# A change to a kernel

A Trainium2 kernel in Tile. Each change is traced through the code before it is run; then its result is given, and at the end why.

## The inputs

From the reference program:

~~~python
D_MODEL = 1024
BATCH = 1
SEQ = 512
DEPTH = 1
D_MIX = D_MODEL
MLA_HEADS = 4
QK_NOPE_DIM = 128
QK_ROPE_DIM = 64
QK_HEAD_DIM = QK_NOPE_DIM + QK_ROPE_DIM
V_HEAD_DIM = 128
Q_LORA_RANK = 256
KV_LORA_RANK = 128
ROPE_THETA = 10000.0
ATTN_Q_BLOCK = 128
MLA_WIDTH = MLA_HEADS * V_HEAD_DIM
SG_HEADS = 4
SG_HEAD_DIM = 128
SG_WIDTH = SG_HEADS * SG_HEAD_DIM
SG_CHUNK = 128
IN_COLS = Q_LORA_RANK + KV_LORA_RANK + QK_ROPE_DIM + 2 * SG_WIDTH
PEER_HEADS = 8
PEER_N_KEYS = 128
PEER_N_EXPERTS = PEER_N_KEYS * PEER_N_KEYS
PEER_TOPK = 16
PEER_QUERY_DIM = 256
PEER_HALF_DIM = PEER_QUERY_DIM // 2
PEER_TOKEN_BLOCK = 128
N_MOD = 6
EPS = 1e-6
kernel_name = "hymba_mla_gmlp_peer_adaln_encoder"
_drawn_inputs = setup_inputs
def setup_inputs(seed: int = 0) -> dict:
    key = jax.random.key(seed)
    ks = jax.random.split(key, 26)
    nrm = lambda k, shape, s: jax.random.normal(k, shape, jnp.float32) * s
    gain = lambda k, shape: 1.0 + 0.02 * jax.random.normal(k, shape, jnp.float32)
    L = DEPTH
    positions = (jnp.arange(SEQ, dtype=jnp.int32)[None, :]
                 + jax.random.randint(ks[2], (BATCH, 1), 0, 1024, dtype=jnp.int32))
    return {
        "x": nrm(ks[0], (BATCH, SEQ, D_MODEL), 1.0),
        "c": nrm(ks[1], (BATCH, D_MODEL), 1.0),
        "positions": positions,
        "w_ada": nrm(ks[3], (L, D_MODEL, N_MOD * D_MODEL), 0.5 * D_MODEL ** -0.5),
        "b_ada": nrm(ks[4], (L, N_MOD * D_MODEL), 0.02),
        "g_norm1": gain(ks[5], (L, D_MODEL)),
        "w_in": nrm(ks[6], (L, D_MODEL, IN_COLS), D_MODEL ** -0.5),
        "g_q_a": gain(ks[7], (L, Q_LORA_RANK)),
        "w_uq": nrm(ks[8], (L, Q_LORA_RANK, MLA_HEADS * QK_HEAD_DIM), Q_LORA_RANK ** -0.5),
        "g_kv_a": gain(ks[9], (L, KV_LORA_RANK)),
        "w_ukv": nrm(ks[10], (L, KV_LORA_RANK, MLA_HEADS * (QK_NOPE_DIM + V_HEAD_DIM)), KV_LORA_RANK ** -0.5),
        "g_sg": gain(ks[11], (L, SG_WIDTH)),
        "w_sg": nrm(ks[12], (L, SG_HEADS, SG_CHUNK, SG_CHUNK), SG_CHUNK ** -0.5),
        "b_sg": 1.0 + nrm(ks[13], (L, SG_HEADS, SG_CHUNK), 0.1),
        "g_attn_out": gain(ks[14], (L, MLA_WIDTH)),
        "g_sg_out": gain(ks[15], (L, SG_WIDTH)),
        "w_o": nrm(ks[16], (L, D_MIX, D_MODEL), D_MIX ** -0.5),
        "g_norm2": gain(ks[17], (L, D_MODEL)),
        "w_peer_q": nrm(ks[18], (L, D_MODEL, PEER_HEADS * PEER_QUERY_DIM), D_MODEL ** -0.5),
        "peer_keys": nrm(ks[19], (L, PEER_HEADS, 2, PEER_N_KEYS, PEER_HALF_DIM), PEER_HALF_DIM ** -0.5),
        "peer_u": nrm(ks[20], (L, PEER_N_EXPERTS, D_MODEL), D_MODEL ** -0.5),
        "peer_v": nrm(ks[21], (L, PEER_N_EXPERTS, D_MODEL), PEER_HEADS ** -0.5),
        "g_final": gain(ks[22], (D_MODEL,)),
    }
def setup_inputs(seed=0):
    import zlib
    import numpy as np
    out = dict(_drawn_inputs(seed))
    spreads = {}
    factors = {'g_norm1': 7.572,
     'g_q_a': 8.0,
     'g_kv_a': 8.0,
     'g_sg': 142.685,
     'b_sg': 29.864,
     'g_attn_out': 21.407,
     'g_sg_out': 51.919,
     'g_norm2': 26.112,
     'g_final': 23.003}
    for name, (base, spread) in spreads.items():
        noise = np.random.default_rng([zlib.crc32(name.encode()), seed]).standard_normal(out[name].shape)
        drawn = base * np.exp(spread * noise) if base else spread * noise
        out[name] = __import__('jax').numpy.asarray(drawn.astype(out[name].dtype))
    for name, factor in factors.items():
        out[name] = (out[name] * factor).astype(out[name].dtype)
    return out
~~~

## The kernel

This version passes the check below.

~~~python
from contextlib import ExitStack
import numpy as np
import concourse.bass as bass
import concourse.tile as tile
from concourse import mybir
from concourse._compat import with_exitstack
F32 = mybir.dt.float32
F32R = mybir.dt.float32r
BF16 = mybir.dt.bfloat16
I32 = mybir.dt.int32
U32 = mybir.dt.uint32
AF = mybir.ActivationFunctionType
ALU = mybir.AluOpType
AX = mybir.AxisListType
PSUM = bass.MemoryType.PSUM
P = 128
D = 1024
T = 512
NB = 4
KD = 8
H = 4
PH = 8
K = 16
NS = PH * K
ND = 3
TD = ND * P
GB = 3
NE = 128
AHEAD = 30
AHEAD_Q = 14
GE = 4
TC = 32
NTC = TD // TC
STAIR = ((0, 1, 16, 0), (1, 3, 8, 16), (4, 4, 4, 40), (8, 8, 1, 56))
NC = 64
SCALE = 192.0 ** -0.5
EPS = 1e-6
NEG = -3.0e38
TWO_PI = 6.283185307179586
MAGIC = 12582912.0
C1 = 6.28125
C2 = float(np.float32(TWO_PI - 6.28125))
C3 = float(np.float32(TWO_PI - 6.28125 - float(np.float32(TWO_PI - 6.28125))))
HALF_PI = 1.5707963267948966
PI_LO = 3.1415925
@with_exitstack
def tile_kernel(ctx: ExitStack, tc: tile.TileContext, a: dict, out: bass.AP):
    nc = tc.nc
    ctx.enter_context(nc.allow_low_precision("float32 products as sums of exact float32r parts"))
    def pool(st, name, side=None, space=None):
        kw = {} if space is None else {"space": space}
        return st.enter_context(tc.tile_pool(name=name, bufs=1, side=side, reuse_waits="tile", **kw))
    cp = pool(ctx, "const")
    def const(name, shape, src=None, q=None):
        t = cp.tile(shape, F32, name=name)
        if src is not None:
            (q or nc.gpsimd).dma_start(t, src)
        return t
    def split_into(hi, lo, src, eng=None):
        nc.scalar.copy(hi, src)
        (eng or nc.vector).tensor_sub(lo, src, hi.bitcast(F32))
    def mm3(o, l, r, first, last):
        (lh, ll), (rh, rl) = l, r
        nc.tensor.matmul(o, lhsT=lh, rhs=rh, start=first, stop=False)
        nc.tensor.matmul(o, lhsT=lh, rhs=rl, start=False, stop=False)
        nc.tensor.matmul(o, lhsT=ll, rhs=rh, start=False, stop=last)
    ct = const("ct", [P, KD], a["cT"], nc.sync)
    ident = const("ident_s", [P, P], a["ident"])
    iota = const("iota_s", [P, P], a["iota"])
    bada = const("bada_s", [P, 48], a["b_adaT"])
    g1c = const("g1c", [P, KD], a["g1T"])
    g2c = const("g2c", [P, KD], a["g2T"])
    cqg = const("cqg", [P, 3], a["glatT"])
    bsg = const("bsg_s", [P, H], a["bsgT"])
    freq = const("freq_s", [P, 2], a["freq"])
    ones = const("ones", [P, P])
    nc.gpsimd.memset(ones, 1.0)
    nhalf = const("nhalf", [P, 8])
    nc.gpsimd.memset(nhalf, -0.5)
    halfpi = const("halfpi", [P, 1])
    nc.gpsimd.memset(halfpi, HALF_PI)
    csil = const("csil", [P, KD])
    nc.scalar.activation(csil, ct, AF.Silu)
    gate2 = const("gate2", [P, D])
    x2d = tc.dram_tile([T, D], F32, name="x2d")
    gd = tc.dram_tile([NE // GE, P, NTC, GE, TC], F32, name="gd")
    def rstd_of(ss, n, tag):
        w = ss.shape[-1]
        ms = cp.tile([P, w], F32, name=f"{tag}_ms", tag="rs_ms", bufs=2)
        nc.vector.tensor_scalar(ms, ss, 1.0 / n, EPS, op0=ALU.mult, op1=ALU.add)
        r = cp.tile([P, w], F32, name=f"{tag}_r", tag="rs_r", bufs=6)
        nc.gpsimd.tensor_tensor(r, ms, nhalf[:, :w], op=ALU.pow)
        return r
    right = ExitStack()
    with ExitStack() as fr:
        ps = pool(fr, "ps", space=PSUM)
        B = pool(fr, "B")
        def acc_ps(name):
            return ps.tile([P, 512], F32, name=name, tag="acc", bufs=4)
        def tr_ps(name):
            return ps.tile([P, 512], F32, name=name, tag="tr", bufs=2)
        xs = []
        for b in range(NB):
            t = B.tile([P, D], F32, name=f"x{b}", tag=f"y{b}")
            nc.scalar.dma_start(t, a["x"][b * P:(b + 1) * P, :])
            xs.append(t)
        def mod_group(g):
            acc = B.tile([P, D], F32, name=f"macc{g}", tag="macc")
            for c in range(KD):
                if g < 2:
                    w = M0.tile([P, D], F32, name=f"wada{g}_{c}", tag="wada0", bufs=10)
                    q = nc.sync
                else:
                    w = B.tile([P, D], F32, name=f"wada{g}_{c}", tag="wada", bufs=3)
                    q = nc.gpsimd
                q.dma_start(w, a["w_ada"][c * P:(c + 1) * P, g * D:(g + 1) * D])
                if c == 0:
                    nc.vector.tensor_scalar_mul(acc, w, csil[:, 0:1])
                else:
                    nc.vector.scalar_tensor_tensor(acc, w, csil[:, c:c + 1], acc,
                                                   op0=ALU.mult, op1=ALU.add)
            return acc
        def mod_cols(g):
            acc = mod_group(g)
            p = ps.tile([P, 512], F32, name=f"mcol{g}", tag="mod", bufs=1)
            for j in range(KD):
                nc.tensor.matmul(p[:, j:j + 1], lhsT=acc[:, j * P:(j + 1) * P],
                                 rhs=ones[:, 0:1], start=True, stop=True)
            m = cp.tile([P, KD], F32, name=f"mcolb{g}")
            nc.vector.tensor_add(m, p[:, :KD], bada[:, g * KD:(g + 1) * KD])
            return m
        def mod_scale(g, gcol):
            m = mod_cols(g)
            nc.vector.scalar_tensor_tensor(m, m, 1.0, gcol, op0=ALU.add, op1=ALU.mult)
            return m
        def mod_row(g, row):
            nc.gpsimd.dma_start(row, a["b_ada"][:, g * D:(g + 1) * D].partition_broadcast(P))
            acc = mod_group(g)
            for hf in range(2):
                p = ps.tile([P, 512], F32, name=f"mrow{g}_{hf}", tag="mod", bufs=1)
                sl = slice(hf * 512, (hf + 1) * 512)
                nc.tensor.matmul(p, lhsT=ones, rhs=acc[:, sl], start=True, stop=True)
                nc.vector.tensor_add(row[:, sl], row[:, sl], p)
        def sumsq(src, dst, name):
            w = src.shape[-1]
            sq = B.tile([P, D], BF16, name=name, tag="sq", bufs=1)
            nc.scalar.activation(sq[:, :w], src, AF.Square, accum_out=dst)
        def affine(j, t, p, scol, shcol):
            if j % 2:
                nc.scalar.activation(t, p, AF.Identity, scale=scol[:, j:j + 1], bias=shcol[:, j:j + 1])
            else:
                nc.vector.tensor_scalar(t, p, scol[:, j:j + 1], shcol[:, j:j + 1], op0=ALU.mult, op1=ALU.add)
        def normed_T(src, scol, shcol, dhi, dlo, tag, post=None):
            ss = cp.tile([P, NB], F32, name=f"ss_{tag}")
            for b in range(NB):
                sumsq(src[b], ss[:, b:b + 1], f"sq_{tag}{b}")
            r = rstd_of(ss, D, tag)
            for b in range(NB):
                nc.vector.tensor_scalar_mul(src[b], src[b], r[:, b:b + 1])
            for j in range(KD):
                p = (tr_ps if j % 3 == 2 else acc_ps)(f"trx_{tag}{j}")
                for b in range(NB):
                    nc.tensor.transpose(p[:, b * P:(b + 1) * P], src[b][:, j * P:(j + 1) * P], ident)
                t = B.tile([P, T], F32, name=f"nt_{tag}{j}", tag="nt", bufs=2)
                affine(j, t, p, scol, shcol)
                split_into(dhi[:, j, :], dlo[:, j, :], t)
                if post is not None:
                    post(j, t)
        def load_w(name, src, c0, w):
            res = []
            for kh in range(2):
                raw = B.tile([P, 4, 512], F32, name=f"{name}{kh}r", tag="wr", bufs=2)
                nc.sync.dma_start(
                    raw[:, :, :w],
                    src[kh * 512:(kh + 1) * 512, c0:c0 + w].rearrange("(c p) n -> p c n", p=P))
                hi = B.tile([P, 4, 512], F32R, name=f"{name}{kh}h", tag="wh", bufs=2)
                lo = B.tile([P, 4, 512], F32R, name=f"{name}{kh}l", tag="wl", bufs=2)
                split_into(hi[:, :, :w], lo[:, :, :w], raw[:, :, :w])
                res.append((hi, lo))
            return res
        def proj(name, w, actT, evac):
            pss = [acc_ps(f"{name}{b}") for b in range(NB)]
            for kh in range(2):
                hi, lo = w[kh]
                for b in range(NB):
                    for c in range(4):
                        j = kh * 4 + c
                        bs = slice(b * P, (b + 1) * P)
                        mm3(pss[b], (actT[0][:, j, bs], actT[1][:, j, bs]), (hi[:, c, :], lo[:, c, :]),
                            j == 0, j == KD - 1)
            for b in range(NB):
                evac(b, pss[b])
        m0_st = ExitStack()
        M0 = pool(m0_st, "M0", side="right")
        s1 = mod_scale(1, g1c)
        sh1 = mod_cols(0)
        hT = [B.tile([P, KD, T], F32R, name=f"hT{i}", tag=f"hT{i}") for i in range(2)]
        normed_T(xs, s1, sh1, hT[0], hT[1], "n1")
        m0_st.close()
        qkv_st = ExitStack()
        Q = pool(qkv_st, "QKV", side="right")
        qnh, qnl = [Q.tile([P, H, T], F32R, name=f"qn{i}") for i in "hl"]
        knh, knl = [Q.tile([P, H, T], F32R, name=f"kn{i}") for i in "hl"]
        vv = Q.tile([P, NB, 512], F32, name="vv")
        kr = Q.tile([P, T], F32, name="kr")
        qr = [Q.tile([P, T], F32, name=f"qr{i}") for i in range(2)]
        with ExitStack() as s1st:
            S = pool(s1st, "S1")
            lat = S.tile([P, NB, 384], F32, name="lat")
            lss = S.tile([P, 2, NB], F32, name="lss")
            perm = S.tile([P, P], F32, name="perm_s")
            nc.gpsimd.dma_start(perm, a["perm"])
            wuq = S.tile([P, 2, 768], F32, name="wuq_s")
            wukv = S.tile([P, 1024], F32, name="wukv_s")
            posi = S.tile([P, T], I32, name="posi", tag="t0")
            nc.gpsimd.dma_start(posi, a["positions"].partition_broadcast(P))
            ang = S.tile([P, T], F32, name="ang", tag="t1")
            nc.vector.tensor_copy(ang, posi)
            nc.vector.tensor_scalar_mul(ang, ang, freq[:, 0:1])
            rn = S.tile([P, T], F32, name="rn", tag="t2")
            nc.vector.tensor_scalar(rn, ang, 1.0 / TWO_PI, MAGIC, op0=ALU.mult, op1=ALU.add)
            nc.vector.tensor_scalar_add(rn, rn, -MAGIC)
            for cst in (C1, C2, C3):
                nc.vector.scalar_tensor_tensor(ang, rn, -cst, ang, op0=ALU.mult, op1=ALU.add)
            nc.vector.tensor_scalar(ang, ang, PI_LO, -PI_LO, op0=ALU.min, op1=ALU.max)
            sin = S.tile([P, T], F32, name="sin")
            cos = S.tile([P, T], F32, name="cos")
            nc.scalar.activation(rn, ang, AF.Abs)
            nc.scalar.activation(sin, ang, AF.Sin, scale=freq[:, 1:2])
            nc.scalar.activation(cos, rn, AF.Sin, scale=-1.0, bias=halfpi[:, 0:1])
            def rope_from(p, o, name):
                raw = S.tile([P, T], F32, name=f"{name}_raw", tag="t1")
                nc.scalar.copy(raw, p)
                sw = tr_ps(f"{name}_sw")
                nc.tensor.matmul(sw, lhsT=perm, rhs=raw, start=True, stop=True)
                t = S.tile([P, T], F32, name=f"{name}_t", tag="t2")
                nc.vector.tensor_mul(t, sw, sin)
                nc.vector.tensor_mul(o, raw, cos)
                nc.vector.tensor_add(o, o, t)
            wl = load_w("wl", a["w_in"], 0, 512)
            nc.sync.dma_start(wuq, a["w_uq"].rearrange("(c p) n -> p c n", p=P))
            nc.sync.dma_start(wukv, a["w_ukv"])
            pss = [acc_ps(f"lat{b}") for b in range(NB)]
            pk = ps.tile([P, 512], F32, name="krp", tag="oacc", bufs=1)
            for kh in range(2):
                hi, lo = wl[kh]
                for b in range(NB):
                    for c in range(4):
                        j = kh * 4 + c
                        bs = slice(b * P, (b + 1) * P)
                        mm3(pss[b][:, :384], (hT[0][:, j, bs], hT[1][:, j, bs]),
                            (hi[:, c, :384], lo[:, c, :384]), j == 0, j == KD - 1)
                for c in range(4):
                    j = kh * 4 + c
                    mm3(pk, (hi[:, c, 384:], lo[:, c, 384:]), (hT[0][:, j, :], hT[1][:, j, :]),
                        j == 0, j == KD - 1)
            for b in range(NB):
                p = pss[b]
                sumsq(p[:, :256], lss[:, 0, b:b + 1], f"sql{b}")
                sumsq(p[:, 256:384], lss[:, 1, b:b + 1], f"sqk{b}")
                nc.vector.tensor_copy(lat[:, b, :], p[:, :384])
            rope_from(pk, kr, "kr")
            rq = rstd_of(lss[:, 0, :], 256, "rq")
            rkv = rstd_of(lss[:, 1, :], 128, "rkv")
            cT = S.tile([P, 3, T], F32, name="cT_s")
            for b in range(NB):
                nc.vector.tensor_scalar_mul(lat[:, b, :256], lat[:, b, :256], rq[:, b:b + 1])
                nc.vector.tensor_scalar_mul(lat[:, b, 256:], lat[:, b, 256:], rkv[:, b:b + 1])
            for j in range(3):
                p = tr_ps(f"trl{j}")
                for b in range(NB):
                    nc.tensor.transpose(p[:, b * P:(b + 1) * P], lat[:, b, j * P:(j + 1) * P], ident)
                nc.scalar.activation(cT[:, j, :], p, AF.Copy, scale=cqg[:, j:j + 1])
            for i in range(2):
                p = acc_ps(f"qr{i}")
                for c in range(2):
                    nc.tensor.matmul(p, lhsT=wuq[:, c, 512 + i * P:512 + (i + 1) * P], rhs=cT[:, c, :],
                                     start=c == 0, stop=c == 1)
                rope_from(p, qr[i], f"qr{i}")
            for h in range(H):
                p = acc_ps(f"qn{h}")
                for c in range(2):
                    nc.tensor.matmul(p, lhsT=wuq[:, c, h * P:(h + 1) * P], rhs=cT[:, c, :],
                                     start=c == 0, stop=c == 1)
                split_into(qnh[:, h, :], qnl[:, h, :], p)
                p = acc_ps(f"kn{h}")
                nc.tensor.matmul(p, lhsT=wukv[:, h * P:(h + 1) * P], rhs=cT[:, 2, :], start=True, stop=True)
                split_into(knh[:, h, :], knl[:, h, :], p)
            for b in range(NB):
                p = acc_ps(f"v{b}")
                nc.tensor.matmul(p, lhsT=cT[:, 2, b * P:(b + 1) * P], rhs=wukv[:, 512:], start=True, stop=True)
                nc.scalar.copy(vv[:, b, :], p)
        S = pool(fr, "S2")
        gsg = S.tile([P, 512], F32, name="gsg_s")
        nc.gpsimd.dma_start(gsg, a["g_sg"].partition_broadcast(P))
        wsg = S.tile([P, H, P], F32, name="wsg_s")
        nc.gpsimd.dma_start(wsg, a["w_sgT"])
        yss = cp.tile([P, 2, NB], F32, name="yss")
        vss = cp.tile([P, NB], F32, name="vss")
        yn = [B.tile([P, D], F32, name=f"yn{b}", tag=f"y{b}") for b in range(NB)]
        gate1 = S.tile([P, D], F32, name="gate1")
        go = S.tile([P, D], F32, name="go_s")
        nc.gpsimd.dma_start(go, a["g_out"].partition_broadcast(P))
        wv = load_w("wv", a["w_in"], 1024, 512)
        def evac_v(b, p):
            nc.scalar.activation(yn[b][:, :512], p, AF.Gelu)
            sumsq(yn[b][:, :512], vss[:, b:b + 1], f"sqv{b}")
        proj("vp", wv, hT, evac_v)
        mod_row(2, gate1)
        sh2 = mod_cols(3)
        s2 = mod_scale(4, g2c)
        mod_row(5, gate2)
        wu = load_w("wu", a["w_in"], 512, 512)
        proj("up", wu, hT, lambda b, p: nc.scalar.activation(yn[b][:, 512:], p, AF.Gelu))
        rv = rstd_of(vss, 512, "rv")
        vns = {}
        def vnorm(b):
            vns[b] = S.tile([P, 512], F32, name=f"vn{b}", tag="vn", bufs=2)
            nc.vector.scalar_tensor_tensor(vns[b], yn[b][:, :512], rv[:, b:b + 1], gsg,
                                           op0=ALU.mult, op1=ALU.mult)
        def mix(b):
            vn = vns.pop(b)
            p = acc_ps(f"mix{b}")
            for h in range(H):
                nc.tensor.matmul(p[:, h * P:(h + 1) * P], lhsT=wsg[:, h, :],
                                 rhs=vn[:, h * P:(h + 1) * P], start=True, stop=True)
            for h in range(H):
                o = yn[b][:, 512 + h * P:512 + (h + 1) * P]
                nc.vector.scalar_tensor_tensor(o, p[:, h * P:(h + 1) * P], bsg[:, h:h + 1], o,
                                               op0=ALU.add, op1=ALU.mult)
            sumsq(yn[b][:, 512:], yss[:, 1, b:b + 1], f"sqy{b}")
        def attend(b):
            bs = slice(b * P, (b + 1) * P)
            oacc = ps.tile([P, 512], F32, name=f"o{b}", tag="oacc", bufs=1)
            rs = S.tile([P, H], F32, name=f"rs{b}", tag="rs", bufs=2)
            for h in range(H):
                p = acc_ps(f"s{b}_{h}")
                mm3(p, (qnh[:, h, bs], qnl[:, h, bs]), (knh[:, h, :], knl[:, h, :]), True, False)
                r0 = (h % 2) * 64
                nc.tensor.matmul(p, lhsT=qr[h // 2][r0:r0 + 64, bs], rhs=kr[r0:r0 + 64, :],
                                 start=False, stop=True)
                mx = S.tile([P, 1], F32, name=f"mx{b}_{h}", tag="mx", bufs=4)
                nc.vector.reduce_max(mx, p, axis=AX.X)
                nc.vector.tensor_scalar_mul(mx, mx, -SCALE)
                pe = S.tile([P, T], F32, name=f"pe{b}_{h}", tag="pe", bufs=2)
                nc.scalar.activation(pe, p, AF.Exp, scale=SCALE, bias=mx, accum_out=rs[:, h:h + 1])
                pt = tr_ps(f"pt{b}_{h}")
                for c in range(NB):
                    nc.tensor.transpose(pt[:, c * P:(c + 1) * P], pe[:, c * P:(c + 1) * P], ident)
                pts = S.tile([P, T], F32, name=f"pts{b}_{h}", tag="pts", bufs=2)
                nc.vector.tensor_copy(pts, pt)
                for c in range(NB):
                    nc.tensor.matmul(oacc[:, h * P:(h + 1) * P], lhsT=pts[:, c * P:(c + 1) * P],
                                     rhs=vv[:, c, h * P:(h + 1) * P], start=c == 0, stop=c == NB - 1)
            nc.vector.reciprocal(rs, rs)
            for h in range(H):
                sl = slice(h * P, (h + 1) * P)
                nc.vector.tensor_scalar_mul(yn[b][:, sl], oacc[:, sl], rs[:, h:h + 1])
            sumsq(yn[b][:, :512], yss[:, 0, b:b + 1], f"sqa{b}")
        yT = [B.tile([P, KD, T], F32R, name=f"yT{i}", tag=f"hT{i}") for i in range(2)]
        def finish(b, g):
            sl = slice(g * 512, (g + 1) * 512)
            r = rstd_of(yss[:, g, b:b + 1], 512, f"ry{b}{g}")
            t = B.tile([P, T], F32, name=f"nt_y{b}{g}", tag="nt", bufs=2)
            nc.vector.scalar_tensor_tensor(t, yn[b][:, sl], r, go[:, sl], op0=ALU.mult, op1=ALU.mult)
            p = tr_ps(f"try{b}{g}")
            for j in range(4):
                nc.tensor.transpose(p[:, j * P:(j + 1) * P], t[:, j * P:(j + 1) * P], ident)
            js, bs = slice(g * 4, g * 4 + 4), slice(b * P, (b + 1) * P)
            split_into(yT[0][:, js, bs], yT[1][:, js, bs], p.rearrange("p (j t) -> p j t", t=P))
        vnorm(0)
        vnorm(1)
        attend(0)
        attend(1)
        for b in range(NB):
            mix(b)
            if b < 2:
                vnorm(b + 2)
            finish(b, 1)
            if b < 2:
                finish(b, 0)
        for b in (2, 3):
            attend(b)
            finish(b, 0)
        qkv_st.close()
        X = pool(right, "X2", side="right")
        x2 = [X.tile([P, D], F32, name=f"x2_{b}") for b in range(NB)]
        for b in range(NB):
            nc.scalar.dma_start(x2[b], a["x"][b * P:(b + 1) * P, :])
        for hf in range(2):
            sl = slice(hf * 512, (hf + 1) * 512)
            wo = load_w(f"wo{hf}", a["w_o"], hf * 512, 512)
            def evac_o(b, p):
                t = B.tile([P, T], F32, name=f"yg{hf}_{b}", tag="nt", bufs=2)
                nc.vector.tensor_mul(t, p, gate1[:, sl])
                nc.vector.tensor_add(x2[b][:, sl], x2[b][:, sl], t)
            proj(f"yo{hf}", wo, yT, evac_o)
        ss2 = cp.tile([P, NB], F32, name="ss2")
        for b in range(NB):
            nc.scalar.dma_start(x2d[b * P:(b + 1) * P, :], x2[b])
            sumsq(x2[b], ss2[:, b:b + 1], f"sq2{b}")
        r2 = [rstd_of(ss2[:, b:b + 1], D, f"n2{b}") for b in range(NB)]
    pp = pool(ctx, "persist")
    h2T = [pp.tile([P, KD, T], F32R, name=f"h2T{i}") for i in range(2)]
    h2g = pp.tile([P, D], F32, name="h2g")
    i1a = pp.tile([P, NB, PH, K], F32, name="i1a")
    i2a = pp.tile([P, NB, PH, K], F32, name="i2a")
    sca = pp.tile([P, NB, PH, K], F32, name="sca")
    gts = pp.tile([P, NB, PH, K], F32, name="gts")
    idx = pp.tile([P, NS], I32, name="idx")
    actg = pp.tile([P, NS], F32, name="actg")
    wg = pp.tile([P, NS], F32, name="wg")
    psa = pool(ctx, "psa", space=PSUM)
    up = pool(ctx, "upool")
    ar = pool(ctx, "aring")
    a_tiles = {}
    def a_load(e):
        raw = up.tile([P, KD, P], F32, name=f"u{e}r", tag="ur", bufs=3)
        nc.sync.dma_start(raw, a["u_t"][e])
        hi = up.tile([P, KD, P], F32R, name=f"u{e}h", tag="uh", bufs=2)
        lo = up.tile([P, KD, P], F32R, name=f"u{e}l", tag="ul", bufs=2)
        split_into(hi, lo, raw, nc.gpsimd if e < AHEAD else None)
        return hi, lo
    def a_mm(e, p, hl, c):
        mm3(p[:, :TD], (hl[0][:, c, :], hl[1][:, c, :]), (h2T[0][:, c, :TD], h2T[1][:, c, :TD]),
            c == 0, c == KD - 1)
    def a_psum(e):
        return psa.tile([P, 512], F32, name=f"pa{e}", tag="pa", bufs=2)
    def a_gelu(e, p):
        t = ar.tile([P, TD], F32, name=f"a{e}", tag="a", bufs=AHEAD + 1)
        nc.scalar.activation(t, p[:, :TD], AF.Gelu)
        a_tiles[e] = t
    def dense_a(e):
        hl = a_load(e)
        p = a_psum(e)
        for c in range(KD):
            a_mm(e, p, hl, c)
        a_gelu(e, p)
    with ExitStack() as qs:
        psq = pool(qs, "psq", space=PSUM)
        W = pool(qs, "wqp")
        def q_ps(name):
            return psq.tile([P, 512], F32, name=name, tag="q", bufs=6)
        pg = None
        for b in range(NB):
            nc.vector.tensor_scalar_mul(x2[b], x2[b], r2[b])
        pgs = [q_ps(f"h2gp{i}") for i in range(2)]
        for j in range(KD):
            p = q_ps(f"trx2{j}")
            for b in range(NB):
                nc.tensor.transpose(p[:, b * P:(b + 1) * P], x2[b][:, j * P:(j + 1) * P], ident)
            t = W.tile([P, T], F32, name=f"nt2_{j}", tag="qT", bufs=3)
            affine(j, t, p, s2, sh2)
            split_into(h2T[0][:, j, :], h2T[1][:, j, :], t)
            nc.tensor.transpose(pgs[j // 4][:, (j % 4) * P:(j % 4 + 1) * P], t[:, GB * P:(GB + 1) * P], ident)
        for i in range(2):
            nc.scalar.copy(h2g[:, i * 512:(i + 1) * 512], pgs[i])
        right.close()
        R = pool(qs, "route")
        keys = R.tile([P, 2 * PH, P], F32, name="keys_s")
        nc.gpsimd.dma_start(keys, a["keysT"])
        iota_b = R.tile([P, K], BF16, name="iota_b")
        nc.vector.tensor_copy(iota_b, iota[:, :K])
        wq = {}
        def load_wq(i):
            raw = W.tile([P, KD, P], F32, name=f"wq{i}r", tag="wqr", bufs=3)
            nc.sync.dma_start(raw, a["w_peer_q"][i])
            hi = W.tile([P, KD, P], F32R, name=f"wq{i}h", tag="wqh", bufs=2)
            lo = W.tile([P, KD, P], F32R, name=f"wq{i}l", tag="wql", bufs=2)
            split_into(hi, lo, raw, nc.gpsimd)
            wq[i] = (hi, lo)
        load_wq(0)
        load_wq(1)
        scores = {}
        def score(h):
            s_sb = R.tile([P, NB, 2, P], F32, name=f"s{h}", tag="s_sb", bufs=3)
            for f in range(2):
                i = 2 * h + f
                p = q_ps(f"q{i}")
                hi, lo = wq.pop(i)
                for j in range(KD):
                    mm3(p, (hi[:, j, :], lo[:, j, :]), (h2T[0][:, j, :], h2T[1][:, j, :]),
                        j == 0, j == KD - 1)
                if i + 2 < 2 * PH:
                    load_wq(i + 2)
                qT = W.tile([P, T], F32, name=f"qT{i}", tag="qT", bufs=3)
                nc.scalar.copy(qT, p)
                p = q_ps(f"sc{i}")
                for b in range(NB):
                    nc.tensor.matmul(p[:, b * P:(b + 1) * P], lhsT=qT[:, b * P:(b + 1) * P],
                                     rhs=keys[:, i, :], start=True, stop=True)
                nc.scalar.copy(s_sb[:, :, f, :], p.rearrange("p (b n) -> p b n", n=P))
            scores[h] = s_sb
        ahead = 0
        score(0)
        for h in range(PH):
            if h + 1 < PH:
                score(h + 1)
            while ahead < (h + 1) * AHEAD_Q // PH:
                dense_a(ahead)
                ahead += 1
            s_sb = scores.pop(h)
            v12 = R.tile([P, NB, 2, K], F32, name=f"v12_{h}", tag="v12", bufs=2)
            i12 = R.tile([P, NB, 2, K], U32, name=f"i12_{h}", tag="i12", bufs=2)
            for b in range(NB):
                for f in range(2):
                    sv = s_sb[:, b, f, :]
                    v = v12[:, b, f, :]
                    ix = i12[:, b, f, :]
                    tmp = R.tile([P, P], F32, name=f"tmp{h}{b}{f}", tag="tmp", bufs=2)
                    nc.vector.max(v[:, 0:8], sv)
                    nc.vector.max_index(ix[:, 0:8], v[:, 0:8], sv)
                    nc.vector.match_replace(tmp, v[:, 0:8], sv, NEG)
                    nc.vector.max(v[:, 8:16], tmp)
                    nc.vector.max_index(ix[:, 8:16], v[:, 8:16], tmp)
            cand = R.tile([P, NB, NC], F32, name=f"cd{h}", tag="cand", bufs=2)
            for r0, nr, ncol, p0 in STAIR:
                sh = [P, NB, nr, ncol]
                nc.vector.tensor_tensor(
                    cand[:, :, p0:p0 + nr * ncol].rearrange("p b (i j) -> p b i j", j=ncol),
                    v12[:, :, 0, r0:r0 + nr].unsqueeze(3).to_broadcast(sh),
                    v12[:, :, 1, :ncol].unsqueeze(2).to_broadcast(sh), op=ALU.add)
            ci = R.tile([P, NB, K], U32, name=f"ci{h}", tag="ci", bufs=2)
            for b in range(NB):
                cf = cand[:, b]
                cand2 = R.tile([P, NC], F32, name=f"ce{h}{b}", tag="cand2", bufs=2)
                sc = sca[:, b, h, :]
                nc.vector.max(sc[:, 0:8], cf)
                nc.vector.max_index(ci[:, b, 0:8], sc[:, 0:8], cf)
                nc.vector.match_replace(cand2, sc[:, 0:8], cf, NEG)
                nc.vector.max(sc[:, 8:16], cand2)
                nc.vector.max_index(ci[:, b, 8:16], sc[:, 8:16], cand2)
            rt_ = lambda n, dt=F32: R.tile([P, NB, K], dt, name=f"{n}{h}", tag=n, bufs=2)
            t3, t2 = rt_("t3", U32), rt_("t2", U32)
            nc.vector.tensor_single_scalar(t3, ci, 3, op=ALU.logical_shift_right)
            nc.vector.tensor_single_scalar(t2, ci, 2, op=ALU.logical_shift_right)
            row, st = rt_("row"), rt_("rst")
            rcf = R.tile([P, 2, NB, K], BF16, name=f"rcf{h}", tag="rcf", bufs=2)
            nc.vector.scalar_tensor_tensor(row, t3, 5.0, t2, op0=ALU.add, op1=ALU.max)
            nc.vector.scalar_tensor_tensor(row, row, 42.0, ci, op0=ALU.add, op1=ALU.max)
            nc.vector.tensor_scalar(row, row, -48.0, 0.0, op0=ALU.add, op1=ALU.max)
            nc.vector.tensor_copy(rcf[:, 0], row)
            nc.vector.tensor_scalar(st, row, 7.0, 8.0, op0=ALU.mult, op1=ALU.add)
            nc.vector.scalar_tensor_tensor(st, row, 15.0, st, op0=ALU.mult, op1=ALU.min)
            u = rt_("ru")
            nc.vector.tensor_scalar(u, row, 3.0, 24.0, op0=ALU.mult, op1=ALU.add)
            nc.vector.scalar_tensor_tensor(st, u, 48.0, st, op0=ALU.min, op1=ALU.min)
            nc.vector.tensor_add(st, st, row)
            nc.vector.tensor_sub(rcf[:, 1], ci, st)
            i12f = R.tile([P, NB, 2, K], BF16, name=f"i12f{h}", tag="i12f", bufs=2)
            nc.vector.tensor_copy(i12f, i12)
            for f, dst in ((0, i1a), (1, i2a)):
                oh = R.tile([P, NB, K, K], BF16, name=f"oh{h}{f}", tag="oh", bufs=2)
                nc.vector.tensor_tensor(
                    oh.rearrange("p b i j -> p (b i) j"),
                    rcf[:, f].rearrange("p b k -> p (b k)").unsqueeze(2).to_broadcast([P, NB * K, K]),
                    iota_b.unsqueeze(1).to_broadcast([P, NB * K, K]), op=ALU.is_equal)
                nc.vector.tensor_tensor(
                    oh, oh, i12f[:, :, f, :].unsqueeze(2).to_broadcast([P, NB, K, K]), op=ALU.mult)
                nc.vector.tensor_reduce(dst[:, :, h, :], oh, axis=AX.X, op=ALU.add)
        gflat = sca.rearrange("p b h k -> p (b h) k")
        gout = gts.rearrange("p b h k -> p (b h) k")
        nc.vector.tensor_tensor(gout, gflat, gflat[:, :, 0:1].to_broadcast([P, NB * PH, K]), op=ALU.subtract)
        nc.scalar.activation(gout, gout, AF.Exp)
        gsum = R.tile([P, NB * PH], F32, name="gsum")
        nc.vector.reduce_sum(gsum, gout, axis=AX.X)
        nc.vector.reciprocal(gsum, gsum)
        nc.vector.tensor_tensor(gout, gout, gsum.unsqueeze(2).to_broadcast([P, NB * PH, K]), op=ALU.mult)
        flat = lambda t, b: t.rearrange("p b h k -> p b (h k)")[:, b, :]
        nc.vector.scalar_tensor_tensor(idx, flat(i1a, GB), 128.0, flat(i2a, GB), op0=ALU.mult, op1=ALU.add)
    gp = pool(ctx, "gpool")
    with ExitStack() as gs:
        psq = pool(gs, "psg", space=PSUM)
        G = pool(gs, "gbuild")
        tTs = []
        for b in range(ND):
            p = psq.tile([P, 512], F32, name=f"gt{b}", tag="q", bufs=4)
            for i, src in enumerate((i1a, i2a, gts)):
                nc.tensor.transpose(p[:, i * P:(i + 1) * P], flat(src, b), ident)
            tT = G.tile([P, 3, P], F32, name=f"gT{b}")
            nc.scalar.copy(tT, p[:, :384].rearrange("p (i t) -> p i t", t=P))
            tTs.append(tT)
        iob = iota.unsqueeze(1).to_broadcast([P, 4, P])
        NG = TD // 4
        GPS = TC // 4
        o1s, o2s, pgs, stages = {}, {}, {}, {}
        def tok(n):
            return tTs[n * 4 // P], n * 4 % P
        def g_eq(n):
            tT, t0 = tok(n)
            bc = lambda i: tT[:, i, t0:t0 + 4].unsqueeze(2).to_broadcast([P, 4, P])
            o2s[n] = G.tile([P, 4, P], F32, name=f"o2_{n}", tag="o2", bufs=5)
            o1s[n] = G.tile([P, 4, P], F32, name=f"o1_{n}", tag="o1", bufs=6)
            nc.vector.tensor_tensor(o1s[n], iob, bc(0), op=ALU.is_equal)
            if n % 8 in (0, 3, 6):
                nc.vector.tensor_tensor(o1s[n], o1s[n], bc(2), op=ALU.mult)
            nc.vector.tensor_tensor(o2s[n], iob, bc(1), op=ALU.is_equal)
        def g_gate(n):
            tT, t0 = tok(n)
            if n % 8 not in (0, 3, 6):
                for i in range(4):
                    nc.scalar.activation(o1s[n][:, i, :], o1s[n][:, i, :], AF.Copy,
                                         scale=tT[:, 2, t0 + i:t0 + i + 1])
        def g_mm(n):
            pgs[n] = psq.tile([P, 512], F32, name=f"gg{n}", tag="q", bufs=4)
            o1, o2 = o1s.pop(n), o2s.pop(n)
            for i in range(4):
                nc.tensor.matmul(pgs[n][:, i * P:(i + 1) * P], lhsT=o2[:, i, :], rhs=o1[:, i, :],
                                 start=True, stop=True)
        def g_evac(n):
            k, q4 = divmod(n, GPS)
            if q4 == 0:
                stages[k] = G.tile([P, NE, TC], F32, name=f"st{k}", tag="st", bufs=2)
            nc.scalar.copy(stages[k][:, :, q4 * 4:q4 * 4 + 4], pgs.pop(n).rearrange("p (t e) -> p e t", t=4))
            if q4 == GPS - 1:
                nc.sync.dma_start(gd[:, :, k, :, :].rearrange("g p e t -> p g e t"),
                                  stages.pop(k).rearrange("p (g e) t -> p g e t", e=GE))
        nu = AHEAD - ahead
        todo = [[] for _ in range(NG + 12)]
        for k in range(nu):
            e = ahead + k
            s0 = k * NG // nu
            st = {}
            todo[s0].append(lambda e=e, st=st: st.update(hl=a_load(e)))
            for c in range(KD):
                def part(e=e, st=st, c=c):
                    if c == 0:
                        st["p"] = a_psum(e)
                    a_mm(e, st["p"], st["hl"], c)
                todo[s0 + 4 + c * NG // nu // KD].append(part)
            todo[s0 + 5 + NG // nu].append(lambda e=e, st=st: a_gelu(e, st["p"]))
        ahead = AHEAD
        with tc.manual_schedule(engines={nc.tensor.engine, nc.scalar.engine, nc.vector.engine}):
            for i in range(NG + 12):
                if i < NG:
                    g_eq(i)
                if 0 <= i - 1 < NG:
                    g_gate(i - 1)
                if 0 <= i - 3 < NG:
                    g_mm(i - 3)
                for fn in todo[i]:
                    fn()
                if 0 <= i - 5 < NG:
                    g_evac(i - 5)
    pso = pool(ctx, "pso", space=PSUM)
    vp = pool(ctx, "vpool")
    outs = [pso.tile([P, 512], F32, name=f"out{i}") for i in range(2 * ND)]
    accg = gp.tile([P, D], F32, name="accg")
    def gather(src, s, name):
        g = gp.tile([P, D], F32, name=name, tag="g", bufs=4)
        nc.gpsimd.indirect_dma_start(out=g, out_offset=None, in_=src,
                                     in_offset=bass.IndirectOffsetOnAxis(ap=idx[:, s:s + 1], axis=0))
        return g
    def gather_step(n):
        if n < NS:
            g = gather(a["peer_u"], n, f"gu{n}")
            scr = gp.tile([P, D], BF16, name=f"scr{n}", tag="scr", bufs=1)
            nc.vector.scalar_tensor_tensor(scr, g, 1.0, h2g, op0=ALU.mult, op1=ALU.mult,
                                           accum_out=actg[:, n:n + 1])
            if n == NS - 1:
                nc.scalar.activation(wg, actg, AF.Gelu)
                nc.vector.tensor_mul(wg, wg, flat(gts, GB))
        else:
            s = n - NS
            g = gather(a["peer_v"], s, f"gv{s}")
            if s == 0:
                nc.vector.tensor_scalar_mul(accg, g, wg[:, 0:1])
            else:
                nc.vector.scalar_tensor_tensor(accg, g, wg[:, s:s + 1], accg, op0=ALU.mult, op1=ALU.add)
    gt = None
    done = spent = 0
    for e in range(NE):
        if e + AHEAD < NE:
            dense_a(e + AHEAD)
        if e % GE == 0:
            gt = vp.tile([P, NTC, GE, TC], F32, name=f"g{e}", tag="g", bufs=2)
            nc.sync.dma_start(gt, gd[e // GE])
        vraw = vp.tile([P, D], F32, name=f"v{e}r", tag="vr", bufs=2)
        nc.sync.dma_start(vraw, a["peer_v"][e * P:(e + 1) * P, :])
        vh = vp.tile([P, D], F32R, name=f"v{e}h", tag="vh", bufs=2)
        vl = vp.tile([P, D], F32R, name=f"v{e}l", tag="vl", bufs=2)
        nc.scalar.copy(vh, vraw)
        last = nc.vector.tensor_sub(vl, vraw, vh.bitcast(F32))
        w = a_tiles.pop(e)
        wv3 = w.rearrange("p (c t) -> p c t", t=TC)
        nc.vector.tensor_tensor(wv3, wv3, gt[:, :, e % GE, :], op=ALU.mult)
        wh = vp.tile([P, TD], F32R, name=f"w{e}h", tag="wh", bufs=2)
        wl = vp.tile([P, TD], F32R, name=f"w{e}l", tag="wl", bufs=2)
        split_into(wh, wl, w)
        for b in range(ND):
            bs = slice(b * P, (b + 1) * P)
            for hf in range(2):
                sl = slice(hf * 512, (hf + 1) * 512)
                mm3(outs[2 * b + hf], (wh[:, bs], wl[:, bs]), (vh[:, sl], vl[:, sl]), e == 0, e == NE - 1)
        spent += 2 if e + AHEAD < NE else 1
        want = min(2 * NS, 2 * NS * spent // (2 * NE - AHEAD - 4))
        with tc.issue_after(last.ins):
            while done < want:
                gather_step(done)
                done += 1
    gfin = gp.tile([P, D], F32, name="gfin", tag="g", bufs=4)
    nc.sync.dma_start(gfin, a["g_final"].partition_broadcast(P))
    for b in (GB, 0, 1, 2):
        xr = vp.tile([P, D], F32, name=f"xr{b}", tag="vr", bufs=2)
        nc.sync.dma_start(xr, x2d[b * P:(b + 1) * P, :])
        y = up.tile([P, D], F32, name=f"yf{b}", tag="ur", bufs=3)
        if b == GB:
            nc.vector.tensor_mul(y, accg, gate2)
        else:
            for hf in range(2):
                sl = slice(hf * 512, (hf + 1) * 512)
                nc.vector.tensor_mul(y[:, sl], outs[2 * b + hf], gate2[:, sl])
        nc.vector.tensor_add(y, y, xr)
        ss = gp.tile([P, 1], F32, name=f"ssf{b}", tag="ssf", bufs=2)
        nc.scalar.activation(xr, y, AF.Square, accum_out=ss)
        r = rstd_of(ss, D, f"fin{b}")
        nc.vector.scalar_tensor_tensor(y, y, r[:, 0:1], gfin, op0=ALU.mult, op1=ALU.mult)
        nc.sync.dma_start(out[b * P:(b + 1) * P, :], y)
def arrays_of(i):
    def cols(v, n):
        return np.asarray(v).reshape(n, P).T
    w_in = np.asarray(i["w_in"])[0]
    w_uq = np.asarray(i["w_uq"])[0].reshape(256, H, 192)
    w_ukv = np.asarray(i["w_ukv"])[0].reshape(128, H, 256)
    inv = (np.float32(1.0) / (np.float32(10000.0) ** (np.arange(0, 64, 2, dtype=np.float32) / np.float32(64)))).astype(np.float32)
    freq = np.empty((P, 2), np.float32)
    freq[:, 0] = np.tile(inv, 4)
    freq[:, 1] = np.tile(np.repeat(np.float32([-1, 1]), 32), 2)
    perm = np.zeros((P, P), np.float32)
    for m in range(P):
        perm[m ^ 32, m] = 1.0
    peer_u = np.asarray(i["peer_u"])[0]
    arr = {
        "x": np.asarray(i["x"])[0],
        "cT": cols(i["c"], KD),
        "positions": np.asarray(i["positions"]).reshape(1, T),
        "w_ada": np.asarray(i["w_ada"])[0],
        "b_ada": np.asarray(i["b_ada"]),
        "b_adaT": cols(i["b_ada"], 48),
        "g1T": cols(i["g_norm1"], KD),
        "w_in": np.concatenate([w_in[:, :448], w_in[:, 384:448], w_in[:, 448:]], axis=1),
        "glatT": np.concatenate([cols(i["g_q_a"], 2), cols(i["g_kv_a"], 1)], axis=1),
        "w_uq": np.concatenate([w_uq[:, :, :128].reshape(256, 512), w_uq[:, :, 128:].reshape(256, 256)], axis=1),
        "w_ukv": np.concatenate([w_ukv[:, :, :128].reshape(128, 512), w_ukv[:, :, 128:].reshape(128, 512)], axis=1),
        "g_sg": np.asarray(i["g_sg"]).reshape(1, 512),
        "w_sgT": np.asarray(i["w_sg"])[0].transpose(2, 0, 1),
        "bsgT": np.asarray(i["b_sg"])[0].T,
        "g_out": np.concatenate([np.asarray(i["g_attn_out"]), np.asarray(i["g_sg_out"])], axis=1),
        "w_o": np.asarray(i["w_o"])[0],
        "g2T": cols(i["g_norm2"], KD),
        "w_peer_q": np.asarray(i["w_peer_q"])[0].reshape(KD, P, 2 * PH, P).transpose(2, 1, 0, 3),
        "keysT": np.asarray(i["peer_keys"])[0].transpose(3, 0, 1, 2).reshape(P, 2 * PH, P),
        "peer_u": peer_u,
        "u_t": peer_u.reshape(NE, P, KD, P).transpose(0, 3, 2, 1),
        "peer_v": np.asarray(i["peer_v"])[0],
        "g_final": np.asarray(i["g_final"]).reshape(1, D),
        "ident": np.eye(P, dtype=np.float32),
        "iota": np.tile(np.arange(P, dtype=np.float32), (P, 1)),
        "perm": perm,
        "freq": freq,
    }
    return {n: np.ascontiguousarray(v) for n, v in arr.items()}
def kernel(**inputs):
    import concourse.bacc as bacc
    from concourse.bass_utils import run_bass_kernel_spmd
    nc = bacc.Bacc("TRN2", target_bir_lowering=False, num_devices=1)
    arrays = arrays_of(inputs)
    aps = {n: nc.dram_tensor(n, v.shape, mybir.dt.from_np(v.dtype), kind="ExternalInput").ap()
           for n, v in arrays.items()}
    out = nc.dram_tensor("out_0_dram", (T, D), F32, kind="ExternalOutput").ap()
    with tile.TileContext(nc) as tc:
        tile_kernel(tc, aps, out)
    r = run_bass_kernel_spmd(nc, [arrays], core_ids=[0])
    return np.asarray(r.results[0]["out_0_dram"]).reshape(1, T, D)
~~~

## The check

Each version is built for the chip and then run in the instruction-level simulator with its race detector on. The run must end, and the outputs must be finite and agree with the reference within bounds. A version can fail by a data race, a semaphore race, a deadlock, NaN or inf, wrong values, a read of memory that it has not written, or a refusal by the build. The simulator fills memory that was never written with NaN and refuses most reads of bytes that still belong to an earlier tile. Tile gives a tile its slot at its first write; tiles of one tag take their slots in the order in which the code first writes them, while other ready work may be reordered; a deadlock over slots is found when the kernel is built.

## Change 1, to the kernel above

~~~diff
--- before.py
+++ after.py
@@ -27,7 +27,7 @@
 GB = 3
 NE = 128
 AHEAD = 30
-AHEAD_Q = 14
+AHEAD_Q = 17
 GE = 4
 TC = 32
 NTC = TD // TC
@@ -88,7 +88,7 @@
         w = ss.shape[-1]
         ms = cp.tile([P, w], F32, name=f"{tag}_ms", tag="rs_ms", bufs=2)
         nc.vector.tensor_scalar(ms, ss, 1.0 / n, EPS, op0=ALU.mult, op1=ALU.add)
-        r = cp.tile([P, w], F32, name=f"{tag}_r", tag="rs_r", bufs=6)
+        r = cp.tile([P, w], F32, name=f"{tag}_r", tag="rs_r", bufs=10)
         nc.gpsimd.tensor_tensor(r, ms, nhalf[:, :w], op=ALU.pow)
         return r
     right = ExitStack()
@@ -99,48 +99,49 @@
             return ps.tile([P, 512], F32, name=name, tag="acc", bufs=4)
         def tr_ps(name):
             return ps.tile([P, 512], F32, name=name, tag="tr", bufs=2)
-        xs = []
-        for b in range(NB):
-            t = B.tile([P, D], F32, name=f"x{b}", tag=f"y{b}")
-            nc.scalar.dma_start(t, a["x"][b * P:(b + 1) * P, :])
-            xs.append(t)
-        def mod_group(g):
+        def mod_load(g, c):
+            if g < 2:
+                w = M0.tile([P, D], F32, name=f"wada{g}_{c}", tag="wada0", bufs=12)
+                q = nc.sync
+            else:
+                w = B.tile([P, D], F32, name=f"wada{g}_{c}", tag="wada", bufs=3)
+                q = nc.gpsimd
+            q.dma_start(w, a["w_ada"][c * P:(c + 1) * P, g * D:(g + 1) * D])
+            return w
+        def mod_group(g, ws=None):
             acc = B.tile([P, D], F32, name=f"macc{g}", tag="macc")
             for c in range(KD):
-                if g < 2:
-                    w = M0.tile([P, D], F32, name=f"wada{g}_{c}", tag="wada0", bufs=10)
-                    q = nc.sync
-                else:
-                    w = B.tile([P, D], F32, name=f"wada{g}_{c}", tag="wada", bufs=3)
-                    q = nc.gpsimd
-                q.dma_start(w, a["w_ada"][c * P:(c + 1) * P, g * D:(g + 1) * D])
+                w = ws[c] if ws else mod_load(g, c)
                 if c == 0:
                     nc.vector.tensor_scalar_mul(acc, w, csil[:, 0:1])
                 else:
                     nc.vector.scalar_tensor_tensor(acc, w, csil[:, c:c + 1], acc,
                                                    op0=ALU.mult, op1=ALU.add)
             return acc
-        def mod_cols(g):
-            acc = mod_group(g)
-            p = ps.tile([P, 512], F32, name=f"mcol{g}", tag="mod", bufs=1)
-            for j in range(KD):
-                nc.tensor.matmul(p[:, j:j + 1], lhsT=acc[:, j * P:(j + 1) * P],
-                                 rhs=ones[:, 0:1], start=True, stop=True)
+        def mod_cols(g, ws=None):
+            acc = mod_group(g, ws)
             m = cp.tile([P, KD], F32, name=f"mcolb{g}")
-            nc.vector.tensor_add(m, p[:, :KD], bada[:, g * KD:(g + 1) * KD])
+            for hf in range(2):
+                p = ps.tile([P, 512], F32, name=f"mcol{g}_{hf}", tag="mod", bufs=1)
+                for j in range(4):
+                    nc.tensor.transpose(p[:, j * P:(j + 1) * P],
+                                        acc[:, (hf * 4 + j) * P:(hf * 4 + j + 1) * P], ident)
+                nc.vector.reduce_sum(m[:, hf * 4:hf * 4 + 4], p.rearrange("p (j k) -> p j k", k=P), axis=AX.X)
+            nc.vector.tensor_add(m, m, bada[:, g * KD:(g + 1) * KD])
             return m
-        def mod_scale(g, gcol):
-            m = mod_cols(g)
+        def mod_scale(g, gcol, ws=None):
+            m = mod_cols(g, ws)
             nc.vector.scalar_tensor_tensor(m, m, 1.0, gcol, op0=ALU.add, op1=ALU.mult)
             return m
         def mod_row(g, row):
-            nc.gpsimd.dma_start(row, a["b_ada"][:, g * D:(g + 1) * D].partition_broadcast(P))
+            nc.gpsimd.dma_start(row[0:1, :], a["b_ada"][:, g * D:(g + 1) * D])
             acc = mod_group(g)
+            nc.vector.tensor_add(acc[0:1, :], acc[0:1, :], row[0:1, :])
             for hf in range(2):
                 p = ps.tile([P, 512], F32, name=f"mrow{g}_{hf}", tag="mod", bufs=1)
                 sl = slice(hf * 512, (hf + 1) * 512)
                 nc.tensor.matmul(p, lhsT=ones, rhs=acc[:, sl], start=True, stop=True)
-                nc.vector.tensor_add(row[:, sl], row[:, sl], p)
+                nc.scalar.copy(row[:, sl], p)
         def sumsq(src, dst, name):
             w = src.shape[-1]
             sq = B.tile([P, D], BF16, name=name, tag="sq", bufs=1)
@@ -192,8 +193,17 @@
                 evac(b, pss[b])
         m0_st = ExitStack()
         M0 = pool(m0_st, "M0", side="right")
-        s1 = mod_scale(1, g1c)
-        sh1 = mod_cols(0)
+        ws1 = [mod_load(1, c) for c in range(KD)]
+        xs = []
+        for b in range(NB):
+            t = B.tile([P, D], F32, name=f"x{b}", tag=f"y{b}")
+            nc.sync.dma_start(t, a["x"][b * P:(b + 1) * P, :])
+            xs.append(t)
+        ws0 = [mod_load(0, c) for c in range(KD)]
+        s1 = mod_scale(1, g1c, ws1)
+        sh1 = mod_cols(0, ws0)
+        mark = cp.tile([P, 1], F32, name="mark")
+        mark = nc.gpsimd.tensor_copy(mark, sh1[:, 0:1])
         hT = [B.tile([P, KD, T], F32R, name=f"hT{i}", tag=f"hT{i}") for i in range(2)]
         normed_T(xs, s1, sh1, hT[0], hT[1], "n1")
         m0_st.close()
@@ -306,17 +316,25 @@
             nc.scalar.activation(yn[b][:, :512], p, AF.Gelu)
             sumsq(yn[b][:, :512], vss[:, b:b + 1], f"sqv{b}")
         proj("vp", wv, hT, evac_v)
-        mod_row(2, gate1)
-        sh2 = mod_cols(3)
-        s2 = mod_scale(4, g2c)
-        mod_row(5, gate2)
+        with tc.issue_after(mark.ins):
+            mod_row(2, gate1)
+            sh2 = mod_cols(3)
+            s2 = mod_scale(4, g2c)
+            mod_row(5, gate2)
         wu = load_w("wu", a["w_in"], 512, 512)
-        proj("up", wu, hT, lambda b, p: nc.scalar.activation(yn[b][:, 512:], p, AF.Gelu))
-        rv = rstd_of(vss, 512, "rv")
+        def u_proj(b):
+            bs = slice(b * P, (b + 1) * P)
+            p = acc_ps(f"up{b}")
+            for j in range(KD):
+                hi, lo = wu[j // 4]
+                mm3(p, (hT[0][:, j, bs], hT[1][:, j, bs]), (hi[:, j % 4, :], lo[:, j % 4, :]),
+                    j == 0, j == KD - 1)
+            nc.scalar.activation(yn[b][:, 512:], p, AF.Gelu)
+        rv = [rstd_of(vss[:, b:b + 1], 512, f"rv{b}") for b in range(NB)]
         vns = {}
         def vnorm(b):
             vns[b] = S.tile([P, 512], F32, name=f"vn{b}", tag="vn", bufs=2)
-            nc.vector.scalar_tensor_tensor(vns[b], yn[b][:, :512], rv[:, b:b + 1], gsg,
+            nc.vector.scalar_tensor_tensor(vns[b], yn[b][:, :512], rv[b], gsg,
                                            op0=ALU.mult, op1=ALU.mult)
         def mix(b):
             vn = vns.pop(b)
@@ -368,19 +386,12 @@
                 nc.tensor.transpose(p[:, j * P:(j + 1) * P], t[:, j * P:(j + 1) * P], ident)
             js, bs = slice(g * 4, g * 4 + 4), slice(b * P, (b + 1) * P)
             split_into(yT[0][:, js, bs], yT[1][:, js, bs], p.rearrange("p (j t) -> p j t", t=P))
-        vnorm(0)
-        vnorm(1)
-        attend(0)
-        attend(1)
         for b in range(NB):
+            vnorm(b)
+            attend(b)
+            u_proj(b)
             mix(b)
-            if b < 2:
-                vnorm(b + 2)
             finish(b, 1)
-            if b < 2:
-                finish(b, 0)
-        for b in (2, 3):
-            attend(b)
             finish(b, 0)
         qkv_st.close()
         X = pool(right, "X2", side="right")
~~~

### Trace

1. The hunks in order:
- `AHEAD_Q` 14→17: more `dense_a` calls in routing, fewer in `todo`; tags ur, uh, ul, pa, a.
- `rs_r` bufs 6→10: 16-byte-class tiles in `cp`.
- `mod_load` split out, `wada0` bufs 10→12, x loads moved.
- `mod_cols`: transposes with `ident` and `reduce_sum` in place of ones-matmuls; PSUM tag mod.
- `mod_row`: bias DMA to `row[0:1, :]`, added into `acc[0:1, :]`; ScalarE evacuation.
- Setup: `ws1`, x on sync, `ws0`, then a `mark` copy on GpSimd.
- `issue_after(mark.ins)` around the four later mod calls; `proj("up")` becomes `u_proj(b)`; `rv` becomes four [P,1] tiles.
- Loop order: vnorm, attend, u_proj, mix, finish(b,1), finish(b,0) for each b. It touches tags hT0/hT1, tr, acc, pe, vn and nt.

2. `AHEAD_Q`. After h=7, `ahead` = 8*17//8 = 17, so `nu` = 13. The last k=12 has s0 = 12*96//13 = 88. Its parts end at 88+4+6 = 98 and its gelu is at 88+5+7 = 100, below 108 entries. Tag pa has 2 buffers: k=0 starts at step 4 and its gelu is at 12; k=1 (s0=7) starts at 11; k=2 (s0=14) starts at 18, after 12. Tag uh: k=2 loads at 14, while k=0's last matmul is at 4+6 = 10. The a ring holds 31 tiles and 30 are made before the final loop. This closes.

3. `rs_r`. First writes run n1, rq, rkv, rv0..rv3, ry01, ry00, ry11, and then ry10 takes n1's slot. n1 was last read in `normed_T`. The later ones take the slots of rq, rkv and rv0, all consumed by then in code order. The count itself raises no wait of its own.

4. `wada0`. Sixteen tiles share 12 slots: ws1[0..7] and ws0[0..3] fill them. ws0[4] waits for ws1[0], which is released by the first `tensor_scalar_mul(acc, w, csil[:, 0:1])`. That op needs only `csil` and the load already issued, and `ct` is loaded on sync before them. ws0[7] waits for ws1[3], likewise. No cycle. Space: B is y 16, macc 4, wada 12, sq 2, nt 4, wr/wh/wl 48, hT 32, which makes 118 KiB. M0 is 48 and const about 7. The total of 173 KiB is under 208.

5. `mod_cols`. `p[q, j*128+k] = acc[k, (hf*4+j)*128+q]`. Reducing the innermost k gives the sum over partitions at partition q, column hf*4+j, the same layout as before. A [P,512] fp32 tile is one bank, VectorE reads it as its single PSUM input, and `m` columns 0-3 and 4-7 are both written before the bias add. The second half waits for the first `reduce_sum` to free the mod slot, which depends on nothing later. Correct.

6. `mod_row`. Is the bias counted once? Only partition 0 of `acc` gets it, and the all-ones matmul sums partitions into every row, so once. `row[0:1]` is written by the DMA before the add reads it, and `nc.scalar.copy(row[:, sl], p)` then covers all 128 rows. Nothing reads the unwritten rows first.

7. `mark`. The tile is written by the GpSimd copy from `sh1[:, 0:1]`, both SBUF, so it is legal for GpSimd. The name is rebound to the instruction and `mark.ins` is used later. The edges run from an earlier instruction to later ones on GpSimd, and that copy reads `sh1`, which needs none of them, so they form no cycle.

8. `rv[b]` is [P,1] in SBUF, from `vss[:, b:b+1]` written by `evac_v(b)`. `vnorm(b)` reads `yn[b][:, :512]` before `attend(b)` overwrites it. `u_proj(b)` writes `yn[b][:, 512:]` before `mix(b)` reads it. Values hold.

9. Now the hT tag. `yT = [B.tile(..., tag=f"hT{i}")...]` shares a single slot with each `hT[i]`. The first write of yT is `split_into(yT[0][:, js, bs], ...)` in `finish(0, 1)`. It needs hT released, and the release depends on all accessors of hT. Before the change, `proj("up", ..., hT, ...)` came wholly before the first finish. Now `u_proj(1)`, `u_proj(2)` and `u_proj(3)` read `hT[0][:, j, bs]` and come after `finish(0, 1)` in code. Can the scheduler run those three ahead of the yT write, since they do not use its data?

10. Tag tr, 2 slots. Iteration 0: attend(0) takes pt0_0..pt0_3, all freed by `tensor_copy(pts, pt)`. Then `try01` takes one slot, and its only readers are the two ops of `split_into` into yT. The ScalarE copy to yT[0] waits for hT0, so `try01` stays held. `try00` takes the other slot and is held the same way. Next in tag order is `pt1_0` in attend(1). First writes in a tag follow code order, so it can neither pass `try00` nor find a slot. pt1_0 is stuck until yT gets its slot.

11. Can `u_proj(1..3)` still get through tag acc (4 slots)? The order is s1_0..s1_3, up1, mix1, s2_0..s2_3, up2, and so on. s1_0 and s1_1 are freed once Exp writes pe1_0 and pe1_1. Tag pe has 2 buffers, and those two are held because their transposes write pt1_0 and pt1_1. So pe1_2 has no slot and s1_2 stays unread by Exp and held; s1_3 too. up1 can take a free slot, Gelu drains it, and mix1 follows from vn1. Then s2_0 and s2_1 take the two remaining slots. Their Exp needs pe2_0, behind pe1_2 in order, so they are held. All four are now s1_2, s1_3, s2_0, s2_1. s2_2 cannot be written, and up2 comes after s2_3.

12. The circle: hT release needs up2 and up3; up2 needs an acc slot; that needs pe1_2; that needs the transposes into pt1_0; that needs a tr slot from try01/try00; that needs yT's slot; that needs hT's release. Moving ready work around does not break it, because each link is a slot or the tag order. Even a lucky choice between the two vn buffers or among mx tiles changes nothing, since neither lies on the circle.

13. Is there another home for yT? B is a `bufs=1` pool, and neither hT nor yT passes `bufs`, so each of hT0 and hT1 has exactly one slot. The suspicion of step 9 follows through to a failure.

14. Weighing: the changed mod path, DMA order, `AHEAD_Q` and `rs_r` close. The interleaving of `u_proj(b)` with `finish(b, ...)` leaves hT live past the first write to yT, with the tr, pe and acc slots closing the cycle on every schedule. The forecast is a slot deadlock found while the kernel is built, before any value is computed.

Verdict before the run: it deadlocks (chance of passing: 4 in 100).

### Result

The version deadlocked.

~~~text
DeadlockException: Deadlock detected!
Tile wo00h_1550 (needed by I-1552, InstTensorCopy from kernel.py::60) is waiting for a slot of tag 'wh' of pool 'B' (bufs=2); all of that tag's slots are held by wu0h_876, wu1h_882.
Tile wo10r_1672 (needed by I-1673, InstDMACopy from kernel.py::174) is waiting for a slot of tag 'wr' of pool 'B' (bufs=2); all of that tag's slots are held by wo00r_1548, wo01r_1554.
Tile yT0_902 (needed by I-1047, InstTensorCopy from kernel.py::60) is waiting for a slot of tag 'hT0' of pool 'B' (bufs=1); all of that tag's slots are held by hT0_187.
Tile pt1_0_1076 (needed by I-1077, InstMatmult from kernel.py::367) is waiting for a slot of tag 'tr' of pool 'ps' (bufs=2); all of that tag's slots are held by try00_1055, try01_1042.
Tile pe1_2_1116 (needed by I-1117, InstActivation from kernel.py::364) is waiting for a slot of tag 'pe' of pool 'S2' (bufs=2); all of that tag's slots are held by pe1_0_1074, pe1_1_1095.
Tile s2_2_1266 (needed by I-1267, InstMatmult from kernel.py::64) is waiting for a slot of tag 'acc' of pool 'ps' (bufs=4); all of that tag's slots are held by s1_2_1108, s1_3_1129, s2_0_1224, s2_1_1245.
If the tiles on a line above must be live at the same time, raise bufs= for their tag or give some of them another tag.
  line 782, in kernel: with tile.TileContext(nc) as tc:
~~~

## Trying a fix

Steps 9 to 12 found it: yT0_902 waits for hT0_187, while try00_1055 and try01_1042 hold tr, pt1_0_1076, pe1_2_1116 and s2_2_1266 stall behind them. All four u_proj calls must precede the first finish; a second loop over b keeps attention and u_proj interleaved.

~~~diff
--- before.py
+++ after.py
@@ -392,4 +392,5 @@
             u_proj(b)
             mix(b)
+        for b in range(NB):
             finish(b, 1)
             finish(b, 0)
~~~

The first loop now writes no yT, so its tr, pe and acc tiles drain, up3 runs and both hT slots free before try01. The wu tiles are released too, which clears the wh and wr lines. No tile is added: rs_r with 10 slots still reuses consumed ones, and yn and yss keep their values until finish. The remaining risk is a second fault in the changed mod loads, mark ordering or AHEAD_Q, which the deadlock hid. Chance of passing: 84 in 100.

The patched version passed the check.

The run confirms that the deadlock is gone and the outputs agree with the reference; the patched version was not run on a chip. The patch cures the fault and gives up the interleaving of `finish` with later attention. "All four u_proj calls must precede the first finish" is too strong: step 11 lets up1 pass. Calling `u_proj` for all four blocks ahead of the loop would also put every reader of hT before the first `finish`, but drops its interleaving; that version was not run. Other hunks passed together, so none is proven alone.

## Why change 1 failed

The first write of a tile waits until every access to the tile before it in the same slot has run, and a tile whose evacuation waits keeps its own slot meanwhile. The rule comes from the code's slot counts, the slot order stated with the check, and the message. Before the change, `proj("up", ..., hT, ...)` stood whole before any `finish`, so no reader of hT lay behind the blocked tags.

On a chip. The build stops while the instructions are being ordered, so no program exists and nothing reaches a chip.

The trace in hindsight. The forecast was right, and by the right cause; steps 9 to 12 decided it. Step 3 is false in one list: "The later ones take the slots of rq, rkv and rv0". With 10 slots, ry21, ry20 and ry31 take those, but ry30 takes rv1's and the four n2 tiles take those of rv2, rv3, ry01 and ry00; the four fin tiles follow. It bears on nothing here. The patched version keeps the `AHEAD_Q`, `rs_r`, `wada0`, modulation and `mark` edits and passed, so no second fault showed in them under the check.

To carry over. When work that uses a tile is interleaved into a loop that also first writes a later tile due in the same slot, check whether every access to the old tile precedes that first write in code. If some come later, follow the slots of the other tags they share with the blocked work.
